# Moving the high-half rounding of the even layer's input weights from GpSimd to ScalarE

A Trainium2 kernel in raw Bass, reviewed for correctness before it was run.

## The reference

~~~python
import math
import jax
import jax.numpy as jnp
from jax import lax
import numpy as np
D_MODEL = 1024
BATCH = 1
SEQ = 1024
DEPTH = 2
DEC_BATCH = 8
DEC_SEQ = 8
PAST_LEN = 8192
PAGE_SIZE = 128
N_EVEN = (DEPTH + 1) // 2
N_ODD = DEPTH // 2
RET_HEADS = 4
RET_DK = D_MODEL // 16
RET_DV = D_MODEL // 8
RET_KEY = RET_HEADS * RET_DK
RET_VALUE = RET_HEADS * RET_DV
RET_CHUNK = 128
ROPE_BASE = 10000.0
LRU_WIDTH = D_MODEL // 2
LRU_BLOCKS = 8
LRU_BLOCK = LRU_WIDTH // LRU_BLOCKS
CONV_W = 4
LRU_C = 8.0
GLA_HEADS = 4
GLA_KEY = D_MODEL // 2
GLA_VALUE = D_MODEL
GLA_DK = GLA_KEY // GLA_HEADS
GLA_DV = GLA_VALUE // GLA_HEADS
GLA_RANK = 16
GLA_TAU = 16.0
GLA_CHUNK = 64
D_FF = 4 * D_MODEL
EPS = 1e-6
EVEN_IN = 2 * RET_KEY + 2 * RET_VALUE + 2 * LRU_WIDTH
EVEN_SPLITS = (RET_KEY, 2 * RET_KEY, 2 * RET_KEY + RET_VALUE, 2 * RET_KEY + 2 * RET_VALUE,
               2 * RET_KEY + 2 * RET_VALUE + LRU_WIDTH)
EVEN_MIX = RET_VALUE + LRU_WIDTH
ODD_IN = 2 * GLA_KEY + 2 * GLA_VALUE + GLA_RANK
ODD_SPLITS = (GLA_KEY, 2 * GLA_KEY, 2 * GLA_KEY + GLA_VALUE, 2 * GLA_KEY + 2 * GLA_VALUE)
kernel_name = 'hybrid_retention_rglru_gla_decode_step'
def rmsnorm(x, g):
    xf = x.astype(jnp.float32)
    y = xf * lax.rsqrt(jnp.mean(xf * xf, axis=-1, keepdims=True) + EPS)
    return (y * g.astype(jnp.float32)).astype(x.dtype)
def head_rms(x):
    return x * lax.rsqrt(jnp.mean(x * x, axis=-1, keepdims=True) + EPS)
def rope(x, pos):
    half = x.shape[-1] // 2
    inv = ROPE_BASE ** (-jnp.arange(half, dtype=jnp.float32) / half)
    ang = pos.astype(jnp.float32)[:, None] * inv[None, :]
    cos = jnp.cos(ang)[None, :, None, :]
    sin = jnp.sin(ang)[None, :, None, :]
    x1, x2 = x[..., :half], x[..., half:]
    return jnp.concatenate([x1 * cos - x2 * sin, x1 * sin + x2 * cos], axis=-1)
def retention_chunked(q, k, v, s0):
    B, T, H, _ = q.shape
    C = math.gcd(T, RET_CHUNK)
    n = T // C
    lg = jnp.log1p(-jnp.exp2(-5.0 - jnp.arange(H, dtype=jnp.float32)))
    idx = jnp.arange(C, dtype=jnp.float32)
    rel = idx[:, None] - idx[None, :]
    decay_mask = jnp.where(rel[None] >= 0, jnp.exp(jnp.maximum(rel, 0.0)[None] * lg[:, None, None]), 0.0)
    q_decay = jnp.exp((idx + 1.0)[:, None] * lg[None, :])
    k_decay = jnp.exp((C - 1.0 - idx)[:, None] * lg[None, :])
    chunk_decay = jnp.exp(C * lg)
    def split(a):
        return a.reshape(B, n, C, H, a.shape[-1]).transpose(1, 0, 2, 3, 4)
    def step(s, blk):
        qc, kc, vc = blk
        scores = jnp.einsum('bihd,bjhd->bhij', qc, kc) * decay_mask[None]
        o = (jnp.einsum('bhij,bjhe->bihe', scores, vc)
             + jnp.einsum('bihd,bhde->bihe', qc * q_decay[None, :, :, None], s))
        s = (s * chunk_decay[None, :, None, None]
             + jnp.einsum('bjhd,bjhe->bhde', kc * k_decay[None, :, :, None], vc))
        return s, o
    s, o = lax.scan(step, s0, (split(q), split(k), split(v)))
    return o.transpose(1, 0, 2, 3, 4).reshape(B, T, H, -1), s
def gla_chunked(q, k, v, log_a, s0):
    B, T, H, _ = q.shape
    C = math.gcd(T, GLA_CHUNK)
    n = T // C
    causal = jnp.tril(jnp.ones((C, C), dtype=bool))
    def split(a):
        return a.reshape(B, n, C, H, a.shape[-1]).transpose(1, 0, 2, 3, 4)
    def step(s, blk):
        qc, kc, vc, gc = blk
        b = jnp.cumsum(gc, axis=1)
        diff = b[:, :, None] - b[:, None, :]
        w = jnp.exp(jnp.where(causal[None, :, :, None, None], diff, -jnp.inf))
        scores = jnp.einsum('bihd,bjhd,bijhd->bhij', qc, kc, w)
        o = (jnp.einsum('bhij,bjhe->bihe', scores, vc)
             + jnp.einsum('bihd,bhde->bihe', qc * jnp.exp(b), s))
        b_last = b[:, -1]
        s = (s * jnp.exp(b_last)[..., None]
             + jnp.einsum('bjhd,bjhe->bhde', kc * jnp.exp(b_last[:, None] - b), vc))
        return s, o
    s, o = lax.scan(step, s0, (split(q), split(k), split(v), split(log_a)))
    return o.transpose(1, 0, 2, 3, 4).reshape(B, T, H, -1), s
def causal_conv(x, buf, w, bias):
    T = x.shape[1]
    full = jnp.concatenate([buf, x], axis=1)
    out = bias[None, None, :] + full[:, 0:T] * w[0]
    for i in range(1, CONV_W):
        out = out + full[:, i:i + T] * w[i]
    return out, full[:, -(CONV_W - 1):]
def rg_lru(x, h0, reset, w_a, b_a, w_i, b_i, lam):
    B, T, W = x.shape
    xb = x.reshape(B, T, LRU_BLOCKS, LRU_BLOCK)
    r = jax.nn.sigmoid(jnp.einsum('btnc,ncd->btnd', xb, w_a.astype(jnp.float32)).reshape(B, T, W) + b_a.astype(jnp.float32))
    i = jax.nn.sigmoid(jnp.einsum('btnc,ncd->btnd', xb, w_i.astype(jnp.float32)).reshape(B, T, W) + b_i.astype(jnp.float32))
    log_a = -LRU_C * r * jax.nn.softplus(-lam.astype(jnp.float32))
    a = jnp.exp(log_a)
    mult = jnp.where(reset[None, :, None], 1.0, jnp.sqrt(-jnp.expm1(2.0 * log_a)))
    b = mult * (i * x)
    b = b.at[:, 0].add(a[:, 0] * h0)
    def combine(lhs, rhs):
        a1, b1 = lhs
        a2, b2 = rhs
        return a1 * a2, a2 * b1 + b2
    _, h = lax.associative_scan(combine, (a, b), axis=1)
    return h, h[:, -1]
def even_mixer(h, pos, ret_s, lru_h, conv_buf, w_in, w_out, conv_w, conv_b, w_a, b_a, w_i, b_i, lam):
    B, T, _ = h.shape
    proj = (h @ w_in).astype(jnp.float32)
    q, k, v, g, xr, xg = jnp.split(proj, EVEN_SPLITS, axis=-1)
    q = rope(q.reshape(B, T, RET_HEADS, RET_DK), pos)
    k = rope(k.reshape(B, T, RET_HEADS, RET_DK), pos) * (RET_DK ** -0.5)
    v = v.reshape(B, T, RET_HEADS, RET_DV)
    ret_o, ret_new = retention_chunked(q, k, v, ret_s.astype(jnp.float32))
    ret_out = jax.nn.silu(g) * head_rms(ret_o).reshape(B, T, RET_VALUE)
    xc, conv_new = causal_conv(xr, conv_buf.astype(jnp.float32), conv_w.astype(jnp.float32), conv_b.astype(jnp.float32))
    hr, lru_new = rg_lru(xc, lru_h.astype(jnp.float32), pos == 0, w_a, b_a, w_i, b_i, lam)
    lru_out = hr * jax.nn.gelu(xg)
    mix = jnp.concatenate([ret_out, lru_out], axis=-1).astype(h.dtype) @ w_out
    return mix, ret_new.astype(ret_s.dtype), lru_new.astype(lru_h.dtype), conv_new.astype(conv_buf.dtype)
def odd_mixer(h, gla_s, w_in, w_gate2, b_gate, norm_w, w_out):
    B, T, _ = h.shape
    proj = (h @ w_in).astype(jnp.float32)
    q, k, v, r, glr = jnp.split(proj, ODD_SPLITS, axis=-1)
    q = q.reshape(B, T, GLA_HEADS, GLA_DK) * (GLA_DK ** -0.5)
    k = k.reshape(B, T, GLA_HEADS, GLA_DK)
    v = v.reshape(B, T, GLA_HEADS, GLA_DV)
    gate_logit = glr @ w_gate2.astype(jnp.float32) + b_gate.astype(jnp.float32)
    log_a = (jax.nn.log_sigmoid(gate_logit) / GLA_TAU).reshape(B, T, GLA_HEADS, GLA_DK)
    o, s_new = gla_chunked(q, k, v, log_a, gla_s.astype(jnp.float32))
    o = head_rms(o) * norm_w.astype(jnp.float32)
    mix = (jax.nn.silu(r) * o.reshape(B, T, GLA_VALUE)).astype(h.dtype) @ w_out
    return mix, s_new.astype(gla_s.dtype)
def trunk(x, pos, ret_s, lru_h, conv_buf, gla_s, norm_mix, norm_mlp, norm_final,
          w_in_even, w_out_even, conv_w, conv_b, lru_w_a, lru_b_a, lru_w_i, lru_b_i, lru_lambda,
          w_in_odd, gla_w_gate2, gla_b_gate, gla_norm, w_out_odd, w_up, w_down):
    rets, lrus, convs, glas = [], [], [], []
    for layer in range(DEPTH):
        h = rmsnorm(x, norm_mix[layer])
        if layer % 2 == 0:
            e = layer // 2
            m, rs, lh, cb = even_mixer(h, pos, ret_s[e], lru_h[e], conv_buf[e], w_in_even[e], w_out_even[e],
                                       conv_w[e], conv_b[e], lru_w_a[e], lru_b_a[e], lru_w_i[e], lru_b_i[e],
                                       lru_lambda[e])
            rets.append(rs)
            lrus.append(lh)
            convs.append(cb)
        else:
            o = layer // 2
            m, gs = odd_mixer(h, gla_s[o], w_in_odd[o], gla_w_gate2[o], gla_b_gate[o], gla_norm[o], w_out_odd[o])
            glas.append(gs)
        x = x + m
        h = rmsnorm(x, norm_mlp[layer])
        x = x + jnp.square(jax.nn.relu(h @ w_up[layer])) @ w_down[layer]
    y = rmsnorm(x, norm_final)
    return y, jnp.stack(rets), jnp.stack(lrus), jnp.stack(convs), jnp.stack(glas)
def setup_inputs(seed: int = 0) -> dict:
    key = jax.random.key(seed)
    ks = jax.random.split(key, 28)
    def nrm(k, shape, scale):
        return jax.random.normal(k, shape, jnp.float32) * scale
    radius = jax.random.uniform(ks[20], (N_EVEN, LRU_WIDTH), jnp.float32, 0.9, 0.999)
    return {
        'x_prompt': nrm(ks[0], (BATCH, SEQ, D_MODEL), 1.0),
        'x_sample': nrm(ks[1], (DEC_BATCH, DEC_SEQ, D_MODEL), 1.0),
        'state_ret': nrm(ks[2], (N_EVEN, DEC_BATCH, RET_HEADS, RET_DK, RET_DV), 0.1),
        'state_lru': nrm(ks[3], (N_EVEN, DEC_BATCH, LRU_WIDTH), 0.5),
        'state_conv': nrm(ks[4], (N_EVEN, DEC_BATCH, CONV_W - 1, LRU_WIDTH), 1.0),
        'state_gla': nrm(ks[5], (N_ODD, DEC_BATCH, GLA_HEADS, GLA_DK, GLA_DV), 0.1),
        'norm_mix': 1.0 + nrm(ks[6], (DEPTH, D_MODEL), 0.02),
        'norm_mlp': 1.0 + nrm(ks[7], (DEPTH, D_MODEL), 0.02),
        'norm_final': 1.0 + nrm(ks[8], (D_MODEL,), 0.02),
        'w_in_even': nrm(ks[9], (N_EVEN, D_MODEL, EVEN_IN), D_MODEL ** -0.5),
        'w_out_even': nrm(ks[10], (N_EVEN, EVEN_MIX, D_MODEL), EVEN_MIX ** -0.5),
        'conv_w': nrm(ks[11], (N_EVEN, CONV_W, LRU_WIDTH), CONV_W ** -0.5),
        'conv_b': nrm(ks[12], (N_EVEN, LRU_WIDTH), 0.02),
        'lru_w_a': nrm(ks[13], (N_EVEN, LRU_BLOCKS, LRU_BLOCK, LRU_BLOCK), LRU_BLOCK ** -0.5),
        'lru_b_a': nrm(ks[14], (N_EVEN, LRU_WIDTH), 0.02),
        'lru_w_i': nrm(ks[15], (N_EVEN, LRU_BLOCKS, LRU_BLOCK, LRU_BLOCK), LRU_BLOCK ** -0.5),
        'lru_b_i': nrm(ks[16], (N_EVEN, LRU_WIDTH), 0.02),
        'lru_lambda': jnp.log(radius) - jnp.log1p(-radius),
        'w_in_odd': nrm(ks[17], (N_ODD, D_MODEL, ODD_IN), D_MODEL ** -0.5),
        'gla_w_gate2': nrm(ks[18], (N_ODD, GLA_RANK, GLA_KEY), GLA_RANK ** -0.5),
        'gla_b_gate': nrm(ks[19], (N_ODD, GLA_KEY), 0.02),
        'gla_norm': 1.0 + nrm(ks[21], (N_ODD, GLA_DV), 0.02),
        'w_out_odd': nrm(ks[22], (N_ODD, GLA_VALUE, D_MODEL), GLA_VALUE ** -0.5),
        'w_up': nrm(ks[23], (DEPTH, D_MODEL, D_FF), D_MODEL ** -0.5),
        'w_down': nrm(ks[24], (DEPTH, D_FF, D_MODEL), 0.5 * D_FF ** -0.5),
    }
def reference(x_prompt, x_sample, state_ret, state_lru, state_conv, state_gla,
              norm_mix, norm_mlp, norm_final, w_in_even, w_out_even, conv_w, conv_b,
              lru_w_a, lru_b_a, lru_w_i, lru_b_i, lru_lambda,
              w_in_odd, gla_w_gate2, gla_b_gate, gla_norm, w_out_odd, w_up, w_down):
    n_p = x_prompt.shape[0]
    dt = x_prompt.dtype
    pos_prompt = jnp.arange(x_prompt.shape[1], dtype=jnp.int32)
    pos_sample = PAST_LEN + jnp.arange(x_sample.shape[1], dtype=jnp.int32)
    ret0 = jnp.zeros((N_EVEN, n_p, RET_HEADS, RET_DK, RET_DV), dt)
    lru0 = jnp.zeros((N_EVEN, n_p, LRU_WIDTH), dt)
    conv0 = jnp.zeros((N_EVEN, n_p, CONV_W - 1, LRU_WIDTH), dt)
    gla0 = jnp.zeros((N_ODD, n_p, GLA_HEADS, GLA_DK, GLA_DV), dt)
    y_prompt, ret_p, lru_p, conv_p, gla_p = trunk(
        x_prompt, pos_prompt, ret0, lru0, conv0, gla0, norm_mix, norm_mlp, norm_final,
        w_in_even, w_out_even, conv_w, conv_b, lru_w_a, lru_b_a, lru_w_i, lru_b_i, lru_lambda,
        w_in_odd, gla_w_gate2, gla_b_gate, gla_norm, w_out_odd, w_up, w_down)
    y_sample, ret_s, lru_s, conv_s, gla_s = trunk(
        x_sample, pos_sample, state_ret, state_lru, state_conv, state_gla, norm_mix, norm_mlp, norm_final,
        w_in_even, w_out_even, conv_w, conv_b, lru_w_a, lru_b_a, lru_w_i, lru_b_i, lru_lambda,
        w_in_odd, gla_w_gate2, gla_b_gate, gla_norm, w_out_odd, w_up, w_down)
    return (y_prompt, y_sample, ret_p, ret_s, lru_p, lru_s, conv_p, conv_s, gla_p, gla_s)
_drawn_inputs = setup_inputs
def setup_inputs(seed=0):
    import zlib
    import numpy as np
    out = dict(_drawn_inputs(seed))
    spreads = {}
    factors = {'norm_mlp': 2.972,
     'norm_final': 2.987,
     'lru_b_a': 8.0,
     'lru_b_i': 7.286,
     'gla_b_gate': 6.762,
     'gla_norm': 6.558}
    for name, (base, spread) in spreads.items():
        noise = np.random.default_rng([zlib.crc32(name.encode()), seed]).standard_normal(out[name].shape)
        drawn = base * np.exp(spread * noise) if base else spread * noise
        out[name] = jnp.asarray(drawn.astype(out[name].dtype))
    for name, factor in factors.items():
        out[name] = (out[name] * factor).astype(out[name].dtype)
    return out
~~~

## The kernel before

This version passed the check below.

Parts that the change does not touch are left out, as marked.

~~~python
from contextlib import ExitStack
import numpy as np
import concourse.bass as bass
from concourse import mybir
ALU = mybir.AluOpType
ACT = mybir.ActivationFunctionType
AX = mybir.AxisListType
F32 = mybir.dt.float32
F32R = mybir.dt.float32r
U32 = mybir.dt.uint32
P = 128
D = 1024
KT = D // P
SEQ = 1024
NS, LS = 8, 8
TS = NS * LS
T = SEQ + TS
PAST = 8192
EPS = 1e-6
GROUPS = [(0, 384), (384, 384), (768, T - 768)]
ENDS = [(0, 416), (416, 416), (832, T - 832)]
CH = 128
CHUNKS = [(c * CH, CH) for c in range(SEQ // CH)] + [(SEQ, TS)]
LAST = len(CHUNKS) - 1
RH, RDK, RDV = 4, 64, 128
HALF = RDK // 2
GH, GDK, GDV = 4, 128, 256
LT = 4
LEVELS = 7
FINE = 5
SPLIT = 4
SLEVELS = 3
TAU = 16.0
FF = 4 * D
FCH = 4
NFC = FF // (FCH * P)
N_EVEN_IN = 20
N_OUT = 8
N_MLP = 2 * FF // P
N_ODD_IN = 25
B_EVEN_IN = 0
B_EVEN_OUT = B_EVEN_IN + N_EVEN_IN
B_MLP0 = B_EVEN_OUT + N_OUT
B_ODD_IN = B_MLP0 + N_MLP
B_ODD_OUT = B_ODD_IN + N_ODD_IN
B_MLP1 = B_ODD_OUT + N_OUT
N_STEPS = B_MLP1 + N_MLP
MLP_BODY = ([("up", 1, j) for j in range(4)] + [("down", 0, j) for j in range(4)]
            + [("up", 2, j) for j in range(4)] + [("down", 1, j) for j in range(4)])
MLP_HEAD = [("up", 0, j) for j in range(4)]
MLP_TAIL = [("up", 7, j) for j in range(4)] + [("down", 6, j) for j in range(4)] + [("down", 7, j) for j in range(4)]
MLP_TURNS = (NFC - 2) // 2
HT = T // 2
BN = HT // 2
KORD = (0, 2, 1, 3)
BLOCKS = NFC - 1
PRODUCTS = (("A11", 0, 6, True), ("S1", 1, 0, True), ("S3", 2, 2, True), ("S2", 4, 4, True),
            ("S4", 6, 0, False), ("A12", 5, 6, False), ("A22", 3, 2, False))
LAST_BANK = ((4, 5, 0), (1, 6, 7))
LAST_AFTER = ((2, 2, 1), (1, 0, 0))
END_BANK = (4, 5, 0, 1, 6, 2, 3)
SECOND = (B_EVEN_IN + 1, B_MLP0 + 1, B_ODD_IN + 1, B_MLP1 + 1)
MS_BANK = (6, 7, 6)
APART = tuple(range(B_EVEN_IN + 9, B_EVEN_IN + 16, 2))
EARLY = (B_EVEN_IN + 2, 0)
APART_G2 = B_ODD_OUT
HIGH_BY_ACT = range(B_ODD_IN + 2, B_ODD_IN + 24)
def second(n):
    return isinstance(n, int) and n in SECOND
def apart(n):
    return isinstance(n, int) and n in APART
def early(n, g):
    return isinstance(n, int) and (n, g) == EARLY
def ms_bank(r, g):
    return MS_BANK[g] if r else 6
C_NORM = 0
C_CW = 40
C_CB = 56
C_BA = 60
C_BI = 64
C_LAM = 68
C_BG = 72
C_GN = 76
N_PRM = 78
A_ID, A_MASK, A_MASKS = 0, 128, 640
A_DQ, A_DQS, A_DK, A_DKS = 896, 1024, 1088, 1216
A_OH, A_GC = 1280, 1288
N_CSA = 1292
G_ID, G_MASK = 0, P
G_MASKS = G_MASK + CH + FINE * CH // 2
G_OH = G_MASKS + TS + SLEVELS * TS // 2
G_RS = G_OH + NS
N_CSG = G_RS + TS
N_CST = max(N_CSA, N_CSG)
EORDER = [0, 1, 2, 3, 4, 5, LAST, 6, 7]
NORM_BANK = (3, 4, 5, 7)
LOGS = "natural_log_exp_and_others"
def even_schedule():
# ... lines 99 to 143 left out
UNITS = odd_units()
UNIT_AT = {u: n for n, u in enumerate(UNITS)}
ORDER = [0, 1, 2, 3, 4, 5, 8, 6, 7]
PLACES = [(h, c) for h in range(GH) for c in ORDER]
PAIRS = NS // 2
CU_BANK = (7, 5, 7, 5)
# ... lines 150 to 170 left out
def odd_schedule():
    S = lambda unit: [("S", UNIT_AT[unit], g) for g in range(3)]
# ... lines 173 to 236 left out
def build(nc, xT, ws, prm_in, csa, csg, cs_in, wla, wli, wg2_in, st_ret, st_lru, st_conv, st_gla,
          yT, retp_o, rets_o, lru_o, conv_o, glap_o, glas_o, x_spill):
    ctx = ExitStack()
    with ctx:
        def sb(name, shape, dt=F32):
            return ctx.enter_context(nc.sbuf_tensor(name, shape, dt))
        def freed(name, shape, dt=F32):
            with nc.sbuf_tensor(name, shape, dt) as t:
                return t
        def sem(name):
            return ctx.enter_context(nc.semaphore(name))
        X = sb("X", [P, 8, T])
        RA0 = freed("RA0", [P, 2, 8, T], F32R)
        GA = freed("GA", [P, 16, T])
        RA1 = sb("RA1", [P, 2, 8, T], F32R)
        EB = freed("EB", [P, 16, T])
        RB = sb("RB", [P, 2, 8, T], F32R)
        WR = sb("WR", [P, 2, 1024])
        WH = sb("WH", [P, 2, 1024], F32R)
        WL = sb("WL", [P, 2, 1024], F32R)
        WS = freed("WS", [P, 2, 768], F32R)
        CST = sb("CST", [P, 1536])
        RS = sb("RS", [P, T])
        FEW = sb("FEW", [P, N_PRM + 4])
        PRM, ZERO, EPST = FEW[:, 0:N_PRM], FEW[:, N_PRM:N_PRM + 2], FEW[:, N_PRM + 2:]
        ONES = sb("ONES", [P, P])
        N_SMALL = 3456
        RAWR = freed("RAWR", [P, 4, T], F32R)
        RAW = freed("RAW", [P, 4, T])
        SMALL = sb("SMALL", [P, N_SMALL + T])
        EV = OD = SMALL[:, 0:N_SMALL]
        TR = SMALL[:, N_SMALL:N_SMALL + T]
        LW = TR[:, 0:1024].rearrange("p (w f n) -> p w f n", w=2, f=4)
        KV, MK = TR[:, 0:768], TR[:, 0:1024]
        block_cols = RA1[:, :, :, :].rearrange("p a t n -> p (a t n)")
        BS = block_cols[:, 0:28 * HT].rearrange("p (s h k n) -> p s h k n", s=7, h=2, k=2)
# ... lines 273 to 275 left out
        SR = EV[:, 0:256].rearrange("p (a d) -> p a d", a=2)
        SC = [EV[:, 256:768], EV[:, 2136:2648]]
        KVT = [KV, EV[:, 1368:2136]]
        KM = [w.rearrange("p (b d) -> p b d", b=2) for w in (EV[0:TS, 2648:3160], EV[0:TS, 768:1280])]
        SM = EV[:, 1024:1368]
        MIXED = [4, 5, 6, 7, 0, 1, 2, 3]
        PS = ctx.enter_context(nc.psum_tensor("PS", [P, 8, 512], F32))
        SQT = TR[:, :]
        CO = SM[:, 0:108].rearrange("p (f s w) -> p f s w", f=4, s=9)
        LO = SM[:, 108:144].rearrange("p (f s) -> p f s", f=4)
        H0 = SM[:, 144:176].rearrange("p (f s) -> p f s", f=4)
        CV = SM[:, 176:272].rearrange("p (f s w) -> p f s w", f=4, s=8)
        LV = SM[:, 272:336].rearrange("p (v f) -> p v f", f=4)
        TM = SM[:, 336:344]
# ... lines 290 to 360 left out
        RST = [EB[:, 2 + a, 0:NS * P].rearrange("p (b d) -> p b d", b=NS) for a in range(2)]
        KN = EB[:, 14:16, :]
        NB = EB[:, 0:2, :].rearrange("p a t -> p (a t)")[:, 0:RH * 384].rearrange("p (h n) -> p h n", h=RH)
# ... lines 364 to 368 left out
        GLR = GA[:, 6, :]
# ... lines 370 to 380 left out
        GDEC = OD[:, 2944:2960]
        gRT = [OD[:, 2560:2944], OD[:, 3072:3456]]
        rounded = RA1[:, :, :, :].rearrange("p a t n -> p (a t n)")[0:96, 7 * T + at[0]:]
        GLH, WGH = rounded[:, 0:T], rounded[:, T:T + GH * GDK]
# ... lines 385 to 392 left out
        RING = [3 * t + g for t in range(8) for g in range(3) if (t, g) not in ((6, 2), (7, 2))]
# ... lines 394 to 430 left out
        N_AHEAD = sum(i[0] == "L" for i in odd[:odd.index(("B", 0, 0))])
# ... lines 432 to 443 left out
        def _(sp):
            def load(n, slot):
                sp.dma_start(WR[:, slot, :], ws[bass.ts(n, P), :]).then_inc(w_loaded[slot], 16)
            load(0, 0)
            sp.wait_ge(x_loaded[4], 16)
# ... lines 449 to 454 left out
            for w, src in enumerate((wla, wli)):
                for half in range(2):
                    sp.dma_start(LW[64 * half:64 * (half + 1), w, :, 64 * half:64 * (half + 1)],
                                 src[half]).then_inc(lw_loaded, 16)
            with sp.Fori(1, N_STEPS // 2) as i:
                for slot in range(2):
                    sp.wait_ge(w_split, 2 * i + slot - 1)
# ... lines 462 to 474 left out
        def _(pool):
            def parts(n, half, slot, first):
                pool.wait_ge(w_loaded[slot], 16 * half + 16)
                if not first:
                    pool.wait_ge(gemm_done, 6 * n - 6)
                nc.gpsimd.tensor_tensor(WH[:, slot, :], WR[:, slot, :], ZERO[:, 0:1].to_broadcast([P, 1024]),
                                        ALU.add).then_inc(w_high, 1)
                pool.wait_ge(w_high, n + 1)
                nc.gpsimd.tensor_tensor(WL[:, slot, :], WR[:, slot, :], WH[:, slot, :].bitcast(F32),
                                        ALU.subtract).then_inc(w_split, 1)
            def low_part(n, slot):
                pool.wait_ge(w_high, n + 1)
                nc.gpsimd.tensor_tensor(WL[:, slot, :], WR[:, slot, :], WH[:, slot, :].bitcast(F32),
                                        ALU.subtract).then_inc(w_split, 1)
            def blocks(n, slot, sig):
                pool.wait_ge(wa_high, sig + 1)
                w = WR[:, slot, :]
                a11, a12, a21, a22 = (w[:, 256 * q:256 * (q + 1)] for q in range(4))
                def lower(out, of, high):
                    return nc.gpsimd.tensor_tensor(out, of, high.bitcast(F32), ALU.subtract)
                lower(WL[:, slot, 0:512], w[:, 0:512], WH[:, slot, 0:512]).then_inc(wa_ready, 1)
                lower(WL[:, slot, 768:1024], a22, WH[:, slot, 768:1024]).then_inc(wa_ready, 1)
                pool.wait_ge(wa_ready, 2 * sig + 2)
                nc.gpsimd.tensor_tensor(a22, a21, a22, ALU.add).then_inc(w_comb, 1)
                pool.wait_ge(w_comb, 4 * sig + 1)
                nc.gpsimd.tensor_tensor(a21, a11, a21, ALU.subtract).then_inc(w_comb, 1)
                pool.wait_ge(w_comb, 4 * sig + 2)
                nc.gpsimd.tensor_tensor(a11, a22, a11, ALU.subtract).then_inc(w_comb, 1)
                pool.wait_ge(w_comb, 4 * sig + 3)
                nc.gpsimd.tensor_tensor(a12, a12, a11, ALU.subtract).then_inc(w_comb, 1)
                pool.wait_ge(ws_high, 2 * sig + 1)
                lower(WS[:, 1, 512:768], a22, WS[:, 0, 512:768]).then_inc(ws_ready, 1)
                pool.wait_ge(ws_high, 2 * sig + 2)
                lower(WL[:, slot, 512:768], a21, WH[:, slot, 512:768]).then_inc(ws_ready, 1)
                pool.wait_ge(w_high, n + 1)
                lower(WS[:, 1, 0:512], w[:, 0:512], WS[:, 0, 0:512]).then_inc(w_split, 1)
            def mlp(n0, layer):
                with pool.Fori(0, MLP_TURNS) as i:
                    for m, (kind, c, j) in enumerate(MLP_BODY):
                        n, slot = 16 * i + (n0 + 4 + m), (n0 + m) % 2
                        if kind == "up":
                            parts(n, 8 * i + (n0 + 4 + m) // 2, slot, False)
                        else:
                            blocks(n, slot, turn(layer, i, c, j))
                for m, (kind, c, j) in enumerate(MLP_TAIL if layer == 0 else MLP_TAIL[:8]):
                    n = n0 + 52 + m
                    if kind == "down" and c < BLOCKS:
                        blocks(n, n % 2, turn(layer, 0, c, j))
                    else:
                        parts(n, n // 2, n % 2, False)
            nc.gpsimd.memset(ZERO[:, :], 0.0).then_inc(zero_set, 1)
            pool.wait_ge(zero_set, 1)
            parts(0, 0, 0, True)
            pool.wait_ge(square_used, 7)
            for slot in range(2):
                parts(2 + slot, 1, slot, False)
            with pool.Fori(2, (B_MLP0 + 4) // 2) as i:
                for slot in range(2):
                    parts(2 * i + slot, i, slot, False)
            mlp(B_MLP0, 0)
            for slot in range(2):
                parts(B_ODD_IN + slot, B_ODD_IN // 2, slot, False)
            with pool.Fori(HIGH_BY_ACT[0] // 2, HIGH_BY_ACT[-1] // 2 + 1) as i:
                for slot in range(2):
                    low_part(2 * i + slot, slot)
            with pool.Fori(HIGH_BY_ACT[-1] // 2 + 1, B_MLP1 // 2 + 2) as i:
                for slot in range(2):
                    parts(2 * i + slot, i, slot, False)
            parts(B_MLP1 + 3, (B_MLP1 + 3) // 2, (B_MLP1 + 3) % 2, False)
            mlp(B_MLP1, 1)
            pool.wait_ge(gemm_done, 6 * (B_MLP1 + 56))
            for j in range(4):
                n = N_STEPS - 4 + j
                pool.wait_ge(w_loaded[n % 2], 16 * (n // 2) + 16)
                nc.gpsimd.tensor_tensor(RB[:, 0, j, 0:1024], WR[:, n % 2, :], ZERO[:, 0:1].to_broadcast([P, 1024]),
                                        ALU.add).then_inc(w_high, 1)
                pool.wait_ge(w_high, n + 1)
                nc.gpsimd.tensor_tensor(RB[:, 1, j, 0:1024], WR[:, n % 2, :], RB[:, 0, j, 0:1024].bitcast(F32),
                                        ALU.subtract).then_inc(w_split, 1)
        @block.tensor
        def _(pe):
            def mm(out, lhsT, rhs, start, stop):
                return nc.tensor.matmul(out, lhsT, rhs, start=start, stop=stop, skip_group_check=True)
            def group(n, slot, g, src, tiles, w0, o=0, two=False, after_two=False, signal=2, part=None):
                if g == 0 and o == 0 and part != 1:
                    pe.wait_ge(w_split, n + 1)
                if apart(n) and n == APART[0] and part != 1:
# ... lines 562 to 566 left out
                for j, k in enumerate(tiles):
                    wh = WH[:, slot, (w0 + j) * P:(w0 + j + 1) * P]
                    wl = WL[:, slot, (w0 + j) * P:(w0 + j + 1) * P]
                    hi, lo = src[:, 0, k, s:s + size], src[:, 1, k, s:s + size]
# ... lines 571 to 573 left out
                if part != 0:
                    last.then_inc(gemm_done, signal)
            def step(n, slot, src, after_two=False, norm=None):
                for g in range(3):
# ... lines 578 to 580 left out
            def first_step(n, src, f, norm=None, after_two=False, order=range(KT), between=None):
                slot = n % 2
                pe.wait_ge(w_split, n + 1)
                for at, k in enumerate(order):
# ... lines 585 to 587 left out
                    for g, (s, size) in enumerate(GROUPS):
# ... lines 589 to 593 left out
                        out = PS[:, bank(n, g), 0:size]
                        wh, wl = WH[:, slot, k * P:(k + 1) * P], WL[:, slot, k * P:(k + 1) * P]
                        hi, lo = src[:, 0, k, s:s + size], src[:, 1, k, s:s + size]
                        mm(out, wh, hi, at == 0, False)
                        mm(out, wh, lo, False, False)
                        last = mm(out, wl, hi, False, at == KT - 1)
                        if at == KT - 1:
                            last.then_inc(gemm_done, 2)
                if norm is not None:
                    rms(norm)
# ... lines 604 to 616 left out
            def up_step(n, slot, j, free):
                pe.wait_ge(w_split, n + 1)
                for g, (s, size) in enumerate(GROUPS):
# ... lines 620 to 626 left out
                    for k in range(KT):
# ... lines 628 to 631 left out
                        last = mm(out, wl, hi, False, k == KT - 1)
                    last.then_inc(gemm_done, 2)
            def down_blocks(n, slot, j, layer, sig, made):
                at = reads(layer, sig)
# ... lines 636 to 640 left out
                for name, slot_b, bank0, fresh in PRODUCTS:
# ... lines 642 to 672 left out
                    if name == "A22":
                        last.then_inc(gemm_done, 6)
                    else:
                        last.then_inc(prod_done, 1)
            def down_last(n, slot, j, layer):
                for o in range(2):
                    for g, (s, size) in enumerate(GROUPS):
# ... lines 680 to 688 left out
                        for q, k in enumerate(KORD):
# ... lines 690 to 694 left out
                            last = mm(out, wl, hi, False, q == FCH - 1)
                        last.then_inc(gemm_done, 1)
            def mlp(n0, layer, parts_of, norm):
                first_step(n0, RB, parts_of, norm)
# ... lines 699 to 717 left out
            def last_down(n0):
                pe.wait_ge(a_low, 8)
                for g, (s, size) in enumerate(ENDS):
                    for m in range(KT):
# ... lines 722 to 731 left out
                        for i, k in enumerate(KORD):
# ... lines 733 to 737 left out
                            last = mm(out, wl, hi, False, i == FCH - 1)
                        last.then_inc(gemm_done, 1)
                        if g and m == 1:
                            last_rms(g - 1)
# ... lines 742 to 1049 left out
        def _(act):
# ... lines 1051 to 1055 left out
            A = nc.scalar.activation
# ... lines 1057 to 1065 left out
            def high(f, k, dst, gain):
                scale = 1.0 if gain is None else prm(C_NORM + 8 * gain + k)
                A(dst[:, 0, k, :], X[:, k, :], ACT.Copy, scale=scale).then_inc(h_high, 1)
            def square(r, k, SQ):
                if k > 1:
# ... lines 1071 to 1088 left out
            def mlp(n0, layer, f, gain, norm):
# ... lines 1090 to 1093 left out
                def combine(n, squared, made, q):
                    act.wait_ge(sq_done, squared + 6 * (q + 1))
                    if q == 0:
                        act.wait_ge(gemm_done, 6 * n)
                    A(BS[:, 0, 0, q, :], RAW[:, 2 * q, 0:HT], ACT.Copy).then_inc(bs_high, 1)
                    A(BS[:, 5:7, 0, q, :], pair_of(RAW[:, 2 * q + 1, :]), ACT.Copy).then_inc(bs_high, 1)
                    act.wait_ge(bs_t, made + 4 * q + 2)
                    A(BS[:, 1:3, 0, q, :], pair_of(RAW[:, 2 * q, :]), ACT.Copy).then_inc(bs_high, 1)
                    act.wait_ge(bs_t, made + 4 * q + 4)
                    A(BS[:, 3:5, 0, q, :], pair_of(RAW[:, 2 * q + 1, :]), ACT.Copy).then_inc(bs_high, 1)
                def first_weights(n, half, slot):
                    act.wait_ge(w_loaded[slot], 16 * half + 16)
                    act.wait_ge(gemm_done, 6 * n - 6)
                    A(WH[:, slot, :], WR[:, slot, :], ACT.Copy).then_inc(wa_high, 1)
                def sum_weights(slot, j, sig):
                    act.wait_ge(w_comb, 4 * sig + 1)
                    if j:
                        act.wait_ge(prod_done, 6 * sig - 4)
                    A(WS[:, 0, 512:768], WR[:, slot, 768:1024], ACT.Copy).then_inc(ws_high, 1)
                    act.wait_ge(w_comb, 4 * sig + 2)
                    A(WH[:, slot, 512:768], WR[:, slot, 512:768], ACT.Copy).then_inc(ws_high, 1)
                    act.wait_ge(w_comb, 4 * sig + 4)
                    if j:
                        act.wait_ge(prod_done, 6 * sig - 1)
                    A(WS[:, 0, 0:512], WR[:, slot, 0:512], ACT.Copy).then_inc(w_high, 1)
                def up(n, half, slot, j, squared, made, sig):
                    if j % 2 == 0:
# ... lines 1121 to 1134 left out
                def last_high():
                    act.wait_ge(sq_done, 96 * (layer + 1))
                    act.wait_ge(gemm_done, 6 * (n0 + 56))
                    for k in range(FCH):
                        A(H7[:, k, :], RAW[:, k, :], ACT.Copy).then_inc(a_high, 1)
                for j in range(4):
                    squares(n0 + j, j, range(3))
# ... lines 1142 to 1165 left out
                for k in (4, 5):
                    added(k)
                    square(norm, k, SQ2)
                act.wait_ge(gemm_done, 6 * (n0 + N_MLP))
                for k in range(4, KT):
                    if k > 5:
# ... lines 1172 to 1191 left out
                logs()
                act.wait_ge(rs_log, 3 * 4 + g + 1)
                A(RS[:, end(g)], RS[:, end(g)], ACT.Exp, scale=-0.5).then_inc(rs_ready, 1)
            def last_norm(n0):
                last_squares(n0, 0, range(KT))
                for g in (1, 2):
                    last_squares(n0, g, range(3))
                    last_rstd(g - 1)
                    last_squares(n0, g, range(3, KT))
                last_rstd(2)
            act.dma_start(PRM[:, :], prm_in).then_inc(prm_loaded, 16)
            for k in range(KT):
                act.dma_start(X[:, k, :], xT[k]).then_inc(x_loaded[k], 16)
            act.wait_ge(prm_loaded, 16)
            other(ACT.Ln)
            def first_square(k):
                A(RS[:, :] if k == 0 else EB[:, 8 + k, :], X[:, k, :], ACT.Square).then_inc(square_ready, 1)
            for k in range(KT):
                act.wait_ge(x_loaded[k], 16)
                high(0, k, RA0, 0)
            act.wait_ge(w_split, 1)
            act.wait_ge(w_loaded[1], 16)
            A(WH[:, 1, :], WR[:, 1, :], ACT.Copy).then_inc(w_high, 1)
            for k in range(KT):
                first_square(k)
            rstd(0)
            logs()
            link(A(LV[:, 0, :], PRM[:, C_LAM:C_LAM + LT], ACT.Abs))
            link(A(LV[:, 1, :], LV[:, 0, :], ACT.Exp, scale=-1.0))
            A(LV[:, 2, :], LV[:, 1, :], ACT.Ln, bias=EPST[:, 1:2]).then_inc(lam_act, 1)
            for item in even:
                kind = item[0]
                if kind == "GATE":
                    f = item[1]
                    other(ACT.Sigmoid)
                    for g, (s, size) in enumerate(GROUPS):
                        for w in range(2):
                            q = 2 * (3 * f + g) + w
                            act.wait_ge(gates_done, q + 1)
                            A(EB[:, 4 + 4 * w + f, s:s + size], PS[:, 3 + q % 5, 0:size], ACT.Sigmoid,
                              bias=prm((C_BA, C_BI)[w] + f)).then_inc(gates_read, 1)
                elif kind == "L1":
                    f = item[1]
                    other(ACT.Exp)
                    act.wait_ge(gates_read, 6 * (f + 1))
                    act.wait_ge(lam_ready, 1)
                    act.wait_ge(conv_copied, f + 1)
                    link(A(X[:, f, :], EB[:, 4 + f, :], ACT.Tanh, scale=LV[:, 8, f:f + 1]))
                    A(EB[:, 4 + f, :], EB[:, 4 + f, :], ACT.Exp, scale=LV[:, 9, f:f + 1]).then_inc(l1_act, 1)
                elif kind == "L2":
                    f = item[1]
                    other(ACT.Sqrt)
                    act.wait_ge(l1_dve, f + 1)
                    A(X[:, f, :], X[:, f, :], ACT.Sqrt).then_inc(sqrt_done, 1)
                    other(ACT.Gelu_apprx_tanh)
                    act.wait_ge(psum_free, 6 * (5 + f))
                    A(X[:, 4 + f, :], X[:, 4 + f, :], ACT.Gelu_apprx_tanh).then_inc(gelu_done, 1)
                    if f == LT - 1:
                        act.wait_ge(l2_done, LT)
                        act.dma_start(EB[:, 12:14, :], cs_in).then_inc(cs_loaded, 16)
                        act.dma_start(lru_o, LO).then_inc(stored, 16)
                        act.dma_start(conv_o, CO).then_inc(stored, 16)
                elif kind == "DECAY":
# ... lines 1255 to 1272 left out
                elif kind == "RA":
# ... lines 1274 to 1282 left out
                    A(kv[0:n, 0:256].rearrange("p (h a i) -> p a h i", h=RH, a=2),
                      PS[0:n, 3, 0:256].rearrange("p (a h i) -> p a h i", h=RH, a=2), ACT.Copy).then_inc(kv_copied, 1)
                    act.wait_ge(kv_turned, 2 * k + 2)
                    A(kv[0:n, 256:768], PS[0:n, 4, :], ACT.Copy).then_inc(kv_copied, 1)
                elif (kind == "RB" and item[1] < LAST) or item == ("RCO", PAIRS - 1):
                    c = item[1] if kind == "RB" else LAST
                    k = EORDER.index(c)
                    s, n = CHUNKS[c]
                    act.wait_ge(o_done, k + 1)
                    A(X[:, 0:4, s:s + n], PS[:, 6, 0:RH * n].rearrange("p (h t) -> p h t", h=RH), ACT.Copy).then_inc(o_copied, 1)
                    if c == 6:
                        act.wait_ge(s_updated, state(6))
# ... lines 1295 to 1316 left out
                elif kind == "RH":
                    if item[1] == 4:
                        act.wait_ge(gemm_done, 6 * B_EVEN_OUT)
                    high(1, item[1], RA1, None)
                elif kind == "RL":
                    h = item[1]
                    act.wait_ge(gated, RH + h + 1)
                    A(RA1[:, 0, h, 0:768], X[:, h, 0:768], ACT.Copy).then_inc(early_high, 1)
                elif kind == "RES":
                    act.wait_ge(kv_turned, 2 * len(EORDER))
                    for m in range(4):
                        act.dma_start(EB[:, 4 + m, :], xT[m]).then_inc(xr_loaded[m], 16)
                elif kind == "RT":
                    logs()
                    act.wait_ge(rn_log, RH * 3)
                    for h in range(RH):
                        A(NB[:, h, 0:320], NB[:, h, 0:320], ACT.Exp, scale=-0.5).then_inc(rn_rs, 1)
                    for h in range(RH):
                        act.wait_ge(mix_done, h + 1)
                        A(RA1[:, 0, h, 768:T], X[:, h, 768:T], ACT.Copy).then_inc(h_high, 1)
                    act.wait_ge(s_updated, 2 * PAIRS + 8)
                    act.dma_start(retp_o, SR[:, :, :].rearrange("p a d -> p (a d)")).then_inc(stored, 16)
            act.wait_ge(sc_done, len(EORDER))
            for m in range(4, KT):
                act.dma_start(EB[:, 8 + m, :], xT[m]).then_inc(xr_loaded[m], 16)
            act.wait_ge(rs_stored, 32)
            act.wait_ge(stored, 48)
            outputs(B_EVEN_OUT, 2, 1, 1)
            mlp(B_MLP0, 0, 3, 2, 2)
            act.dma_start(WG2, wg2_in).then_inc(g_loaded, 16)
            act.dma_start(CST[:, 0:N_CSG], csg).then_inc(csg_loaded, 16)
            act.dma_start(x_spill, X[:, :, :]).then_inc(x_spilled, 16)
            def next_high(n):
                act.wait_ge(w_loaded[n % 2], 16 * (n // 2) + 16)
                act.wait_ge(gemm_done, 6 * n - 6)
                A(WH[:, n % 2, :], WR[:, n % 2, :], ACT.Copy).then_inc(w_high, 1)
            for item in odd:
                kind = item[0]
                if kind == "S" and item[2] == 0 and item[3:] != (1,) and B_ODD_IN + item[1] + 1 in HIGH_BY_ACT:
                    next_high(B_ODD_IN + item[1] + 1)
                if kind == "GL":
                    act.wait_ge(g_loaded, 16)
                    A(WGH, WG2, ACT.Copy).then_inc(gl_high, 1)
                    act.wait_ge(psum_free, made(("low",)))
                    A(GLH, GLR[0:96, :], ACT.Copy).then_inc(gl_high, 1)
                elif kind == "SPA":
                    h, g0, g1 = item[1:]
                    cols = slice(GROUPS[g0][0], GROUPS[g1 - 1][0] + GROUPS[g1 - 1][1])
                    logs()
                    act.wait_ge(lg_read, nth("L", h, g1 - 1))
                    link(A(gB(h)[:, cols], gSP(h)[:, cols], ACT.Abs))
                    link(A(gB(h)[:, cols], gB(h)[:, cols], ACT.Exp, scale=-1.0))
                    A(gB(h)[:, cols], gB(h)[:, cols], ACT.Ln, bias=EPST[:, 1:2]).then_inc(lg_soft, 1)
                elif kind == "DE":
                    e = item[1]
                    h, g = divmod(e, 3)
                    s, size = GROUPS[g]
                    logs()
                    act.wait_ge(b_ready, softened(e))
                    if e > 1:
                        act.wait_ge(go_done, 3 * (e - 1))
                        act.wait_ge(gkv_turned, 3 * (e - 1))
                    A(gQD[e % 2][:, 0:size], gB(h)[:, s:s + size], ACT.Exp, scale=-1.0 / TAU).then_inc(e_ready, 1)
                    whole = level_size(g, LEVELS - 1)
                    ends = gB(h)[:, s:s + whole].rearrange("p (c n) -> p c n", n=CH)[:, :, CH - 1]
                    A(GDEC[:, 3 * g:3 * g + whole // CH], ends, ACT.Exp, scale=-1.0 / TAU).then_inc(e_ready, 1)
# ... lines 1383 to 1403 left out
                elif kind == "A":
# ... lines 1405 to 1408 left out
                    if k > 1:
                        then = PLACES[k - 2]
                        act.wait_ge(go_done, k - 1)
                        act.wait_ge(gu_done, update(*then, pair=PAIRS - 1) + 1)
                    A(gKVT[k % 2][0:n, :], PS[0:n, 5, 0:384], ACT.Copy).then_inc(gkv_copied, 1)
                    if c == 3:
                        if h:
# ... lines 1416 to 1420 left out
                elif (kind == "B" and item[2] < LAST) or (kind == "CO" and item[2] == PAIRS - 1):
# ... lines 1422 to 1426 left out
                    A(X[:, 2 * h:2 * h + 2, s:s + n],
                      PS[:, 6, 0:256].rearrange("p (v t) -> p v t", v=2)[:, :, 0:n], ACT.Copy).then_inc(go_copied, 1)
                    if c == 6:
                        act.wait_ge(gs_updated, update(h, LAST, PAIRS - 1) + 1)
# ... lines 1431 to 1463 left out
                elif kind == "MEH":
                    k = item[1]
                    act.wait_ge(gn_done, 3 * GH - 1)
                    act.wait_ge(gmix_done, 20 + 2 * (k - 6))
                    A(RA1[:, 0, k, 0:768], X[:, k, 0:768], ACT.Copy).then_inc(early_high, 1)
                elif kind == "MT":
                    k = item[1]
# ... lines 1471 to 1473 left out
                    act.wait_ge(gn_done, 3 * GH + k - 6)
                    A(RA1[:, 0, k, 768:T], X[:, k, 768:T], ACT.Copy).then_inc(h_high, 1)
                    if k == KT - 1:
                        act.wait_ge(gemm_done, made(("r", 7)))
                        for t in range(KT):
                            act.dma_start(EB[:, t, :], x_spill[:, t, :]).then_inc(xr_loaded[t], 16)
# ... lines 1480 to 1483 left out
        def _(dve):
            V = nc.vector
# ... lines 1486 to 1509 left out
            def project(n, g, dst, norm):
                s, size = GROUPS[g]
                dve.wait_ge(rs_ready, 3 * norm + g + 1)
                dve.wait_ge(gemm_done, 6 * n + 2 * (g + 1))
                V.tensor_tensor(dst, PS[:, bank(n, g), 0:size], RS[:, s:s + size], ALU.mult).then_inc(psum_free, 2)
            def outputs(n0, turn, f, gain, norm, at):
                for m in range(N_OUT):
                    dve.wait_ge(xr_loaded[m], 16 * (turn + 1))
                    for g, (s, size) in enumerate(GROUPS):
                        dve.wait_ge(gemm_done, 6 * (n0 + m) + 2 * (g + 1))
                        V.tensor_tensor(X[:, m, s:s + size], PS[:, bank(n0 + m, g), 0:size], EB[:, at(m), s:s + size],
                                        ALU.add).then_inc(psum_free, 2)
# ... lines 1522 to 1526 left out
            def mlp(n0, layer, f, gain, norm):
                def up(n, j, first):
                    for g, (s, size) in enumerate(GROUPS):
                        if first:
                            dve.wait_ge(rs_ready, 3 * (norm - 1) + g + 1)
                        dve.wait_ge(gemm_done, 6 * n + 2 * (g + 1))
                        V.scalar_tensor_tensor(RAW[:, j, s:s + size], PS[:, 3 * (j % 2) + g, 0:size], 0.0, RS[:, s:s + size],
                                               ALU.max, ALU.mult).then_inc(psum_free, 2)
# ... lines 1535 to 1563 left out
                def blocks(n, j, sig, tail=False):
# ... lines 1565 to 1569 left out
                    for q, ((name, _, bank0, _), to) in enumerate(zip(PRODUCTS, (s16, x[1][1], x[1][1], s16, x[0][1], x[0][0],
                                                                                   x[1][0]))):
                        if name == "A22":
                            dve.wait_ge(gemm_done, 6 * n + 6)
                        else:
                            dve.wait_ge(prod_done, 6 * sig + q + 1)
# ... lines 1576 to 1595 left out
                def down(n, j):
                    for o in range(2):
                        for g, (s, size) in enumerate(GROUPS):
                            dve.wait_ge(gemm_done, 6 * n + 3 * o + g + 1)
                            x = X[:, 2 * j + o, s:s + size]
                            V.tensor_tensor(x, PS[:, LAST_BANK[o][g], 0:size], x, ALU.add).then_inc(psum_free, 1)
# ... lines 1602 to 1660 left out
            OUT_AT = [(0, 0, 0, 0, 0), (0, 2, 4, 6, 8), (0, 2, 4, 5, 5)]
            def last_down(n0):
                for g, (s, size) in enumerate(ENDS):
                    for m in range(KT):
                        q = KT * g + m
                        dve.wait_ge(gemm_done, 6 * (n0 + 60) + q + 1)
                        if q == 0:
                            dve.wait_ge(psum_free, 6 * (n0 + 60))
# ... lines 1669 to 1694 left out
            dve.wait_ge(w_split, 1)
            dve.wait_ge(w_high, 2)
            V.tensor_tensor(WL[:, 1, :], WR[:, 1, :], WH[:, 1, :].bitcast(F32), ALU.subtract).then_inc(w_split, 1)
            for k in range(1, KT):
                first_add(k)
# ... lines 1700 to 1919 left out
            for item in odd:
                kind = item[0]
                if kind == "S" and item[3:] != (0,):
# ... lines 1923 to 1933 left out
                    elif UNITS[u][0] == "q":
                        s, size = GROUPS[g]
                        dve.wait_ge(rs_ready, 3 * 2 + g + 1)
                        dve.wait_ge(gemm_done, 6 * n + 2 * (g + 1))
                        V.scalar_tensor_tensor(odd_dst(u, g), PS[:, bank(n, g), 0:size], float(GDK) ** -0.5, RS[:, s:s + size],
                                               ALU.mult, ALU.mult).then_inc(psum_free, 2)
# ... lines 1940 to 2129 left out
def constants():
    f32 = np.float32
    pos = np.concatenate([np.arange(SEQ), np.tile(PAST + np.arange(LS), NS)]).astype(f32)
    inv = (10000.0 ** (-np.arange(HALF) / HALF)).astype(f32)
    ang = (pos[None, :] * inv[:, None]).astype(f32).astype(np.float64)
    cs = np.stack([np.tile(np.cos(ang), (RH, 1)), np.tile(np.sin(ang), (RH, 1))], 1).astype(f32)
# ... lines 2136 to 2203 left out
def kernel(**inputs):
# ... lines 2205 to 2233 left out
    args = [nc.dram_tensor(k, v.shape, F32, kind="ExternalInput").ap() for k, v in arrays.items()]
    args += [nc.dram_tensor(k, s, F32, kind="ExternalOutput").ap() for k, s in outs.items()]
    args.append(nc.dram_tensor("x_spill", (P, KT, T), F32, kind="Internal").ap())
# ... lines 2237 to 2248 left out
~~~

## The change

Each of the even layer's input weight tiles is split into a rounded high part `WH` and a remainder `WL` before the TensorE steps use it. For sixteen of the even layer's twenty input steps, the change has ScalarE produce `WH` with an `ACT.Copy`, one step ahead, while GpSimd computes only the subtraction through `low_part`. This reuses the arrangement already in place for the odd layer (`HIGH_BY_ACT`, `next_high`). It halves GpSimd's work per step so that the weight split no longer holds up the matmuls.

~~~diff
--- before.py
+++ after.py
@@ -64,8 +64,9 @@
 APART = tuple(range(B_EVEN_IN + 9, B_EVEN_IN + 16, 2))
 EARLY = (B_EVEN_IN + 2, 0)
 APART_G2 = B_ODD_OUT
 HIGH_BY_ACT = range(B_ODD_IN + 2, B_ODD_IN + 24)
+HIGH_EVEN = range(B_EVEN_IN + 4, B_EVEN_IN + 20)
 def second(n):
     return isinstance(n, int) and n in SECOND
 def apart(n):
     return isinstance(n, int) and n in APART
@@ -527,9 +528,12 @@
             parts(0, 0, 0, True)
             pool.wait_ge(square_used, 7)
             for slot in range(2):
                 parts(2 + slot, 1, slot, False)
-            with pool.Fori(2, (B_MLP0 + 4) // 2) as i:
+            with pool.Fori(HIGH_EVEN[0] // 2, HIGH_EVEN[-1] // 2 + 1) as i:
+                for slot in range(2):
+                    low_part(2 * i + slot, slot)
+            with pool.Fori(HIGH_EVEN[-1] // 2 + 1, (B_MLP0 + 4) // 2) as i:
                 for slot in range(2):
                     parts(2 * i + slot, i, slot, False)
             mlp(B_MLP0, 0)
             for slot in range(2):
@@ -1218,10 +1222,16 @@
             logs()
             link(A(LV[:, 0, :], PRM[:, C_LAM:C_LAM + LT], ACT.Abs))
             link(A(LV[:, 1, :], LV[:, 0, :], ACT.Exp, scale=-1.0))
             A(LV[:, 2, :], LV[:, 1, :], ACT.Ln, bias=EPST[:, 1:2]).then_inc(lam_act, 1)
+            def next_high(n):
+                act.wait_ge(w_loaded[n % 2], 16 * (n // 2) + 16)
+                act.wait_ge(gemm_done, 6 * n - 6)
+                A(WH[:, n % 2, :], WR[:, n % 2, :], ACT.Copy).then_inc(w_high, 1)
             for item in even:
                 kind = item[0]
+                if kind == "S" and item[2] == 0 and item[3:] != (1,) and item[1] + 1 in HIGH_EVEN:
+                    next_high(item[1] + 1)
                 if kind == "GATE":
                     f = item[1]
                     other(ACT.Sigmoid)
                     for g, (s, size) in enumerate(GROUPS):
@@ -1345,12 +1355,8 @@
             mlp(B_MLP0, 0, 3, 2, 2)
             act.dma_start(WG2, wg2_in).then_inc(g_loaded, 16)
             act.dma_start(CST[:, 0:N_CSG], csg).then_inc(csg_loaded, 16)
             act.dma_start(x_spill, X[:, :, :]).then_inc(x_spilled, 16)
-            def next_high(n):
-                act.wait_ge(w_loaded[n % 2], 16 * (n // 2) + 16)
-                act.wait_ge(gemm_done, 6 * n - 6)
-                A(WH[:, n % 2, :], WR[:, n % 2, :], ACT.Copy).then_inc(w_high, 1)
             for item in odd:
                 kind = item[0]
                 if kind == "S" and item[2] == 0 and item[3:] != (1,) and B_ODD_IN + item[1] + 1 in HIGH_BY_ACT:
                     next_high(B_ODD_IN + item[1] + 1)
~~~

## The check

The check is the build for the chip, then a run in the instruction-level simulator with its race detector on. The run must end, and the outputs must be finite and agree with the reference within bounds. The ways it can end:

A. it passes
B. a data race: two accesses to the same memory (SBUF, PSUM or DRAM) that nothing orders, a PSUM bank conflict among them
C. a semaphore race: a wait that different increments can meet, or an increment or clear that is not ordered with a wait and can change what the wait sees
D. deadlock or hang: instructions wait on each other for ever, whether the build finds the cycle, the simulator stops, or the run times out
E. NaN or inf turns up in an output or on the way
F. wrong values: finite, but they differ from the reference by more than the check allows
G. a read of memory that was never written or still holds another tile's data, or an access out of bounds
H. the build refuses the kernel: no space, an operand or instruction that the hardware rules do not allow, or a check of the builder such as low-precision accumulation
I. the chip stops the program with an error

## The review, before the run

**Ranges.** `HIGH_EVEN` is n = 4..19. GpSimd's `Fori(2, 10)` runs `low_part` for 4..19, and `Fori(10, 16)` runs `parts` for 20..31, so `mlp(B_MLP0, 0)` still begins its own work at n = 32. ScalarE calls `next_high(item[1] + 1)` at `S(3,0)` through `S(18,0)`. The `item[3:] != (1,)` test keeps a step split in two from being counted twice. Each n gets one `w_high` and one `w_split` increment. Safe.

**WR.** `load(n + 2)` waits for `w_split >= n + 1`. That increment comes from the subtraction, which waits for `w_high >= n + 1`, so ScalarE's read is finished before the reload. `next_high` waits on `w_loaded` itself. Safe.

**WH and WL against TensorE.** `next_high(n)` waits for `gemm_done >= 6n - 6`, so step n-2, the last user of the slot, is complete. `low_part` no longer waits on `gemm_done` or `w_loaded`, but inherits both through ScalarE's `w_high` increment. The odd layer relies on the same chain. Safe.

**Numerics and dtype.** The Copy into the float32r `WH` is the instruction already used for step 1 and the odd layer. Safe.

**Liveness.** TensorE's step n needs `next_high(n)`, which sits one step earlier in the shared `even` list. It waits only for step n-2. `L2` waits for `psum_free >= 6 * (5 + f)`, and DVE's evacuation of step 4+f must precede it. `RH` 4 waits for all twenty steps and should come after the last `S`. The list itself is not shown, so a small deadlock risk remains.

**Hand-over back to GpSimd.** `low_part(19)` waits for `w_high >= 20` before `parts(20)` adds its own increment. Ordered.

**Hand-over from GpSimd to ScalarE, n = 3 to n = 4.** This place deserves the least trust. `w_high` is one counter fed by two engines. `parts(3)` raises it from 3 to 4 and then executes `pool.wait_ge(w_high, n + 1)`, that is, waits for 4. ScalarE's `next_high(4)` raises the same counter after two waits:
- `w_loaded[0] >= 48`. Load 4 was issued after `w_split >= 3`, which shows only that step 2 was split.
- `gemm_done >= 18`. Steps 0..2 are complete, and TensorE needed only `w_split >= 3` for them.

Neither wait says that `parts(3)` has written `WH[:, 1, :]`. The consumers that would show it are TensorE's step 3 (`w_split >= 4`) and load 5, and ScalarE waits for neither before `S(3,0)`. On paper the increment for tile 4 can take the counter from 3 to 4. That would release GpSimd's wait for tile 3 while its own high part is still in flight. In likely timing GpSimd is far ahead, since `parts(3)` needs only `gemm_done >= 12`, but that is not an ordering.

The earlier hand-over is closed explicitly. `parts(2)` runs after `pool.wait_ge(square_used, 7)`. DVE should raise that count in `first_add`, after its own `w_high >= 2` wait and its `w_split` increment for tile 1. The MLP hand-overs are closed through `w_comb` and the final `w_high` wait in `blocks`. The new boundary has no such line.

The counter-argument is the odd layer, which has the same shape at `B_ODD_IN + 1` to `+ 2` and passed. It may be ordered there by code not shown: if the RMS matmul belongs to the second step (`step` takes a `norm`), ScalarE's `rstd` would already follow `w_split` for `B_ODD_IN + 1`. No similar event can cover step 3 here, because `rstd(0)` precedes the list and concerns only the first steps.

Chances: A 0.35, B 0.05, C 0.48, D 0.07, E 0.01, F 0.02, G 0.01, H 0.01, I 0.00.

Forecast: C

## The result

The version failed with a semaphore race.

~~~text
SemaphoreRace: Activation (I-13672) increments semaphore 103:w_high from 4 to 5 and is not ordered after Pool (I-166)'s wait for it >= 4, which can be met by Pool (I-164) (incremented it to 4) and also by this update: on hardware the wait may pass after either.
~~~

## The repair

A later version passed the same check. Against the failing version:

~~~diff
--- before.py
+++ after.py
@@ -1224,18 +1224,20 @@
             link(A(LV[:, 1, :], LV[:, 0, :], ACT.Exp, scale=-1.0))
             A(LV[:, 2, :], LV[:, 1, :], ACT.Ln, bias=EPST[:, 1:2]).then_inc(lam_act, 1)
             def next_high(n):
                 act.wait_ge(w_loaded[n % 2], 16 * (n // 2) + 16)
                 act.wait_ge(gemm_done, 6 * n - 6)
                 A(WH[:, n % 2, :], WR[:, n % 2, :], ACT.Copy).then_inc(w_high, 1)
             for item in even:
                 kind = item[0]
                 if kind == "S" and item[2] == 0 and item[3:] != (1,) and item[1] + 1 in HIGH_EVEN:
+                    if item[1] + 1 == HIGH_EVEN[0]:
+                        act.wait_ge(w_split, HIGH_EVEN[0])
                     next_high(item[1] + 1)
                 if kind == "GATE":
                     f = item[1]
                     other(ACT.Sigmoid)
                     for g, (s, size) in enumerate(GROUPS):
                         for w in range(2):
                             q = 2 * (3 * f + g) + w
                             act.wait_ge(gates_done, q + 1)
                             A(EB[:, 4 + 4 * w + f, s:s + size], PS[:, 3 + q % 5, 0:size], ACT.Sigmoid,
~~~

## Why

`w_high` is one counter raised by two engines, and Pool waits on it by value. The counts at the start of the kernel are:

- `parts(0, 0, 0, True)` on Pool raises it to 1.
- ScalarE's copy of tile 1 raises it to 2.
- `parts` on Pool raises it to 3 for tile 2 and to 4 for tile 3.
- `next_high(4)`, the first of `HIGH_EVEN`, raises it to 5 from ScalarE.

Inside `parts` for tile 3, Pool issues the add that carries `.then_inc(w_high, 1)` and then `pool.wait_ge(w_high, n + 1)`, which is a wait for 4. By this count these are the message's I-164 and I-166, and ScalarE's I-13672 is the copy in `next_high(4)`.

The wait for 4 is meant to show that the high part of tile 3 is finished. It shows this only if ScalarE's increment cannot arrive while the counter is still 3.

Before that increment `next_high(4)` has two waits. `gemm_done >= 18` covers steps 0 to 2, and TensorE's waits on `w_split` for those steps reach only 3. `w_loaded[0] >= 48` needs load 4. SP's loop shows `sp.wait_ge(w_split, 2 * i + slot - 1)`, which for that load is again 3. The load call itself is left out, so this pairing is an inference. Neither wait reaches past Pool's wait for tile 3, which comes before the increment of `w_split` to 4.

In the simulated order Pool was ahead, hence "from 4 to 5". The detector objects because the other order, where ScalarE takes 3 to 4, is not excluded.

The repair adds a guarded line, `act.wait_ge(w_split, HIGH_EVEN[0])`, a wait for 4 placed before `next_high(4)`. `w_split` reaches 4 only through the subtraction of tile 3. Pool issues that subtraction after its wait on `w_high`, and the subtraction's increment comes later still. ScalarE's increment is therefore ordered after the wait. The value cannot be met in another way, since the next `w_split` increment is in `low_part(4)`, which itself waits for `w_high >= 5`. This is a real ordering, not a way of quieting the check.

It adds no cycle in the printed lines. The subtraction of tile 3 needs `w_loaded[1]`, `gemm_done >= 12` and Pool's own add, and nothing from `next_high(4)`. The later version passed.

One guard is enough because tiles 4 to 19 are all raised by ScalarE in program order, so each value from 5 to 20 has one possible producer. When Pool takes the counter back with `parts(20)`, it has already waited for 20 in `low_part(19)`.

The rest of the repair's hunk is context. In the change, splitting the Pool loops and calling `next_high` in the `even` loop create the new hand-over; moving the definition of `next_high` has nothing to do with the message.

The evidence does not settle why the same shape at the start of `HIGH_BY_ACT` passed. The code that would order it there is partly left out.

## On a chip

The tool message says that on hardware the wait may pass after either increment, so the order is truly missing; the harm would be Pool subtracting a `WH` of tile 3 not yet finished from `WR` and leaving a wrong `WL`. Whether that would be seen is not shown: it needs ScalarE to overtake Pool past `gemm_done >= 18`, and the Trainium skill's page "GPSIMD Engine Reference" reports stale reads where a different core wrote the partitions, while here each core reads back its own.

## The review in hindsight

The review was right in letter and place. The deciding step was listing the two waits of `next_high(4)` and asking what each proves: "Neither wait says that `parts(3)` has written `WH[:, 1, :]`." Its wait for 4 on Pool, and the two increments that can meet it, match the message. It also held likely timing apart from ordering, and the run bore that out: Pool was ahead and the detector still objected.

One weakness is the choice of precedent. As the closed earlier hand-over it cited `pool.wait_ge(square_used, 7)`, where the counter passes from ScalarE back to Pool. The hand-over in the failing direction, Pool to ScalarE, was also printed: `act.wait_ge(w_split, 1)` stands before ScalarE's copy of tile 1. That is the very form of the repair, and its absence at tile 4 was further evidence to set against the odd layer's unexplained pass.

## What to carry to other kernels

When work moves from one engine to another and both raise the same semaphore, check each hand-over in both directions. Check that the new engine's first increment cannot arrive before the old engine's own increments that its last `>=` wait is meant to count, for instance because it is ordered after that wait; that it comes after the data it needs itself is not enough. Write down what each wait before that first increment proves, with its number, and look for one that the old engine can satisfy only after its wait. A run in which the old engine happens to be ahead does not supply the order, and a similar hand-over that passes elsewhere may be ordered by other code.
